# A change to a kernel

A Trainium2 kernel in Tile. Each change is traced through the code before it is run; then its result is given, and at the end why.

## The inputs

From the reference program:

~~~python
D_MODEL = 2048
BATCH = 1
SEQ = 256
DEPTH = 1
GRID_W = 64
CTX_LEN = 256
D_MIX = D_MODEL
HG_WIDTH = D_MIX // 2
HG_HEADS = 8
HG_DK = HG_WIDTH // HG_HEADS
HG_DV = HG_WIDTH // HG_HEADS
HG_CHUNK = 64
RG_WIDTH = D_MIX - HG_WIDTH
RG_BLOCKS = 8
RG_BW = RG_WIDTH // RG_BLOCKS
RG_CONV = 4
RG_C = 8.0
FFN_CONV = 3
D_FF = 11 * D_MODEL // 4
N_PROJ = 5 * HG_WIDTH + 2 * RG_WIDTH
EPS = 1e-6
kernel_name = "hybrid_hgrn2_rglru_dit_trunk"
_first_inputs = setup_inputs
_narrow_inputs = setup_inputs
~~~

The reference program's inputs, by name, type and shape:

~~~text
x: float32 [1, 256, 2048]
c: float32 [1, 2048]
ctx: float32 [1, 256, 2048]
c_ctx: float32 [2048]
w_mod: float32 [1, 2048, 12288]
b_mod: float32 [1, 12288]
norm_g: float32 [1, 4, 2048]
w_in: float32 [1, 2048, 7168]
hg_lower_bounds: float32 [1, 2, 1024]
hg_norm_g: float32 [1, 1024]
rg_conv_w: float32 [1, 4, 1024]
rg_conv_b: float32 [1, 1024]
rg_wa: float32 [1, 2, 8, 128, 128]
rg_ba: float32 [1, 2, 1024]
rg_wx: float32 [1, 2, 8, 128, 128]
rg_bx: float32 [1, 2, 1024]
rg_lambda: float32 [1, 2, 1024]
w_out: float32 [1, 2048, 2048]
ffn_w_up: float32 [1, 2048, 11264]
ffn_conv_w: float32 [1, 3, 11264]
ffn_conv_b: float32 [1, 11264]
ffn_w_down: float32 [1, 5632, 2048]
~~~

## The kernel

This version passes the check below.

~~~python
from contextlib import ExitStack
import numpy as np
import concourse.bass as bass
import concourse.tile as tile
from concourse import mybir
from concourse._compat import with_exitstack
F32 = mybir.dt.float32
F32R = mybir.dt.float32r
U8 = mybir.dt.uint8
AF = mybir.ActivationFunctionType
OP = mybir.AluOpType
PSUM = bass.MemoryType.PSUM
D = 2048
KC = D // 128
T = 256
NH = 8
DFF = 11 * D // 4
NJ = DFF // 128
GW = 64
GR = T // GW
EPS = 1e-6
_SM = {}
_off = 0
for _n, _w in (("c", 32), ("g", 64), ("bm", 96), ("lb", 16), ("hg", 8), ("cw", 32), ("cb", 8),
               ("ba", 16), ("bx", 16), ("lam", 16), ("fw", 3 * 2 * NJ), ("fb", 2 * NJ)):
    _SM[_n] = _off
    _off += _w
SMALL = _off
EARLY = [("rx", 0), ("rx", 1), ("rx", 2), ("zf", 0), ("zb", 0), ("v", 0)]
ORDER = [("q", 0), ("zf", 1), ("zb", 1), ("rx", 3), ("v", 1), ("q", 1),
         ("zf", 2), ("zb", 2), ("rg", 0), ("rx", 4), ("v", 2), ("q", 2),
         ("zf", 3), ("zb", 3), ("rg", 1), ("rx", 5), ("v", 3), ("q", 3),
         ("zf", 4), ("zb", 4), ("rg", 2), ("v", 4), ("q", 4),
         ("zf", 5), ("zb", 5), ("rg", 3), ("v", 5), ("q", 5),
         ("zf", 6), ("zb", 6), ("rg", 4), ("rx", 6), ("v", 6), ("q", 6),
         ("zf", 7), ("zb", 7), ("rg", 5), ("v", 7), ("q", 7),
         ("rx", 7), ("g", 0), ("g", 1), ("g", 2), ("rg", 6), ("g", 3), ("g", 4), ("g", 5), ("rg", 7), ("g", 6), ("g", 7)]
BASE = {"q": 0, "zf": 8, "zb": 16, "v": 24, "g": 32, "rx": 40, "rg": 48}
@with_exitstack
def dit_block_kernel(
    ctx: ExitStack,
    tc: tile.TileContext,
    small: bass.AP,
    xs: bass.AP,
    xr: bass.AP,
    rows: bass.AP,
    wmod: bass.AP,
    wearly: bass.AP,
    win: bass.AP,
    wout: bass.AP,
    wup: bass.AP,
    wdn: bass.AP,
    wgate: bass.AP,
    ident_d: bass.AP,
    masks_d: bass.AP,
    sel_d: bass.AP,
    out: bass.AP,
):
    nc = tc.nc
    ctx.enter_context(tc.manual_schedule())
    pe, act, dve, pool = nc.tensor, nc.scalar, nc.vector, nc.gpsimd
    def sub(t, off, dims):
        return bass.AP(tensor=t.tensor, offset=t.offset + off, ap=[list(t.ap[0])] + dims)
    cp = ctx.enter_context(tc.tile_pool(name="cp", bufs=1))
    wp = ctx.enter_context(tc.tile_pool(name="wp", bufs=1))
    mp = ctx.enter_context(tc.tile_pool(name="mp", bufs=2))
    psm = ctx.enter_context(tc.tile_pool(name="psm", bufs=3, space=PSUM))
    psl = ctx.enter_context(tc.tile_pool(name="psl", bufs=2, space=PSUM))
    pss = ctx.enter_context(tc.tile_pool(name="pss", bufs=1, space=PSUM))
    psx = ctx.enter_context(tc.tile_pool(name="psx", bufs=1, space=PSUM))
    def mbank():
        return psm.tile([128, 512], F32, name="mb", tag="mb")
    def lbank():
        return psl.tile([128, 512], F32, name="lv", tag="lv")
    turn = {"s": 0}
    def sbank(which=None):
        if which is None:
            which = turn["s"] = 1 - turn["s"]
        return pss.tile([128, 512], F32, name="sd", tag=f"sd{which}")
    def xbank():
        return psx.tile([128, 512], F32, name="xb", tag="xb")
    sm = cp.tile([128, SMALL], F32, name="sm")
    nc.sync.dma_start(sm, small)
    def P(name, k=0, n=1):
        o = _SM[name] + k
        return sm[:, o:o + n]
    ident = cp.tile([128, 128], F32, name="ident")
    masks = cp.tile([128, 7, 128], U8, name="masks")
    sel = cp.tile([4, 2], F32, name="sel")
    ones = cp.tile([128, 1], F32, name="ones")
    dve.memset(ones, 1.0)
    entries = []
    gens = []
    halves = []
    fetched, ring = {}, {}
    state = {"next": 0, "split": 0, "fetch": 0}
    H = 1024
    LATER = object()
    BACK = ("rg_all", "mod2_all", "mod2_sum", "norms", "mix_gen", "transposes", "gate2", "second_norm", "gate_rows",
            "first_norm")
    RING = 3
    DEPTH = 5
    LEAD = 4
    def add_entry(**e):
        e["half0"] = len(halves)
        e["nh"] = e.get("nh", 2)
        halves.extend((len(entries), h) for h in range(e["nh"]))
        entries.append(e)
    def fetch(upto=None):
        while state["fetch"] < (upto or len(entries)):
            j = state["fetch"]
            if j >= RING:
                e = entries[j - RING]
                if state["next"] <= j - RING if e["nh"] == 0 else state["split"] < e["half0"] + e["nh"]:
                    return
            fetched[j] = wp.tile([128, D], F32, name="wf", tag="wf", bufs=RING)
            n = entries[j]["nh"] * H or D
            nc.sync.dma_start(fetched[j][:, :n], entries[j]["src"])
            state["fetch"] += 1
    def split_to(k, lo=dve):
        while state["split"] <= min(k, len(halves) - 1):
            j, h = halves[state["split"]]
            if j not in fetched:
                return
            wh = wp.tile([128, H], F32R, name="wh", tag="wh", bufs=DEPTH)
            wl = wp.tile([128, H], F32R, name="wl", tag="wl", bufs=DEPTH)
            w = fetched[j][:, h * H:(h + 1) * H]
            if entries[j].get("hi") == "dve":
                dve.tensor_copy(wh, w)
            else:
                act.activation(wh, w, AF.Copy)
            lo.tensor_tensor(wl, w, wh.bitcast(F32), op=OP.subtract)
            ring[state["split"]] = (wh, wl)
            state["split"] += 1
            fetch()
    def step(which=None):
        later = []
        for g in which or list(gens):
            try:
                if next(g) is LATER:
                    later.append(g)
            except StopIteration:
                gens.remove(g)
        for g in later:
            try:
                next(g)
            except StopIteration:
                gens.remove(g)
    def alive(*names):
        return [g for g in gens if g.__name__ in names]
    def drain():
        while gens:
            step()
    def run(upto):
        while state["next"] < upto:
            i = state["next"]
            e = entries[i]
            for name in e.get("after", ()):
                while alive(name):
                    step(alive(name))
            for c in range(e["nt"]):
                split_to(e["half0"] + c * e["nh"] // e["nt"] + LEAD)
                if "pre" in e:
                    e["pre"](c)
                step()
                e["mm"](c, (lambda h: ring[e["half0"] + h]) if e["nh"] else fetched[i])
            if e.get("done"):
                e["done"]()
            state["next"] += 1
            fetch()
    def run_group(n):
        i = state["next"]
        ps = [entries[i + b]["view"]() for b in range(n)]
        for kc in range(KC):
            for b in range(n):
                k = entries[i + b]["half0"]
                entries[i + b]["mmk"](ps[b], kc, lambda h: ring[k + h], kc)
        for b in range(n):
            entries[i + b]["done"]()
        state["next"] += n
    def tasks_after(gen):
        gens.insert(sum(g.__name__ not in BACK for g in gens), gen)
    def add_s1(src, h, n, after, view=None, hi="act", order=range(KC)):
        box = {}
        nt = n // 128
        per = KC // nt
        def start():
            box["ps"] = mbank()[:, :n] if view is None else view()
            return box["ps"]
        def mmk(ps, kc, get, i):
            wh, wl = get(kc // 8)
            w = slice(kc % 8 * 128, (kc % 8 + 1) * 128)
            hh, hl = h["hh"][:, kc, :n], h["hl"][:, kc, :n]
            pe.matmul(ps, wh[:, w], hh, start=(i == 0), stop=False)
            pe.matmul(ps, wh[:, w], hl, start=False, stop=False)
            pe.matmul(ps, wl[:, w], hh, start=False, stop=(i == KC - 1))
        def mm(c, get):
            if c == 0:
                start()
            for i in range(c * per, (c + 1) * per):
                mmk(box["ps"], order[i], get, i)
        def done():
            g = after(box["ps"])
            if g is not None:
                tasks_after(g)
        add_entry(src=src, nt=nt, mm=mm, mmk=mmk, view=start, done=done, hi=hi)
    pre = ExitStack()
    hp = tc.tile_pool(name="hp", bufs=1, side="right")
    hpool = hp.__enter__()
    h1 = {"hh": hpool.tile([128, KC, 512], F32R, name="hh"), "hl": hpool.tile([128, KC, 512], F32R, name="hl")}
    lp_ = tc.tile_pool(name="oyp", bufs=1)
    oyp = lp_.__enter__()
    oy = oyp.tile([128, KC, T], F32, name="oy")
    ot, yt = oy[:, :NH, :], oy[:, NH:, :]
    tp = pre.enter_context(tc.tile_pool(name="tp", bufs=1))
    xt = [oy.rearrange("p (k a) t -> p k (a t)", a=2), tp.tile([128, KC // 2, 512], F32, name="xt")]
    def xk(kc, n=1):
        h, k = divmod(kc, KC // 2)
        return xt[h][:, k:k + n, :] if n > 1 else xt[h][:, k, :]
    mod1 = {}
    def add_mod1(g, q, after, whole):
        rows = 2 if whole else 4
        def mm(c, get):
            if q == 0:
                mod1["ps"] = sbank(g // 4)
            ps = mod1["ps"][0:rows, :]
            for k in range(4):
                if whole:
                    pe.matmul(ps, cs[:, :, 4 * q + k], get[:, k * 512:(k + 1) * 512],
                              start=(q == 0 and k == 0), stop=(q == 3 and k == 3))
                    continue
                wh, wl = get(k // 2)
                cc = c4[:, 4 * q + k, :]
                s = slice(k % 2 * 512, (k % 2 + 1) * 512)
                pe.matmul(ps, cc, wh[:, s], start=(q == 0 and k == 0), stop=False)
                pe.matmul(ps, cc, wl[:, s], start=False, stop=(q == 3 and k == 3))
        def done():
            if q == 3:
                tasks_after(after(mod1["ps"], sel if rows == 4 else ident[0:2, 0:2]))
        add_entry(src=wmod[g, q], nt=1, nh=0 if whole else 2, mm=mm, done=done)
    s1 = cp.tile([128, 2, KC], F32, name="s1")
    sh1 = cp.tile([128, 2, KC], F32, name="sh1")
    def mod1_sums(ps, sel):
        n = sel.shape[0]
        sb = tp.tile([4, 512], F32, name="msb", tag="msb", bufs=2)[0:n, :]
        act.activation(sb, ps[0:n, :], AF.Copy)
        yield
        yield
        for j in range(4):
            pe.matmul(ps[:, 2 * j:2 * j + 2], sb[:, j * 128:(j + 1) * 128], sel, start=True, stop=True)
        yield
        return ps[:, 0:8].rearrange("p (j w) -> p w j", w=2)
    def mod1_shift(g):
        def gen(ps, sel):
            v = yield from mod1_sums(ps, sel)
            b = P("bm", 4 * g, 4)[:, None, :].to_broadcast([128, 2, 4])
            dve.tensor_tensor(sh1[:, :, 4 * g:4 * g + 4], v, b, op=OP.add)
        return gen
    def mod1_scale(g):
        def h1_gen(ps, sel):
            v = yield from mod1_sums(ps, sel)
            b = P("bm", 16 + 4 * g, 4)[:, None, :].to_broadcast([128, 2, 4])
            g0 = P("g", 4 * g, 4)[:, None, :].to_broadcast([128, 2, 4])
            d = s1[:, :, 4 * g:4 * g + 4]
            dve.tensor_tensor(d, v, b, op=OP.add)
            dve.scalar_tensor_tensor(d, d, 1.0, g0, op0=OP.add, op1=OP.mult)
            yield
            while not xdone:
                yield
            for kc in range(4 * g, 4 * g + 4):
                f = tp.tile([128, 512], F32, name="hf", tag="hf", bufs=2)
                for w in range(2):
                    t = slice(w * 256, (w + 1) * 256)
                    act.activation(h1["hh"][:, kc, t], xk(kc)[:, t], AF.Identity,
                                   bias=sh1[:, w, kc:kc + 1], scale=s1[:, w, kc:kc + 1])
                    (pool if 0 < g < 3 else dve).tensor_scalar(
                        f[:, t], xk(kc)[:, t], s1[:, w, kc:kc + 1], sh1[:, w, kc:kc + 1], op0=OP.mult, op1=OP.add)
                dve.tensor_tensor(h1["hl"][:, kc, :], f, h1["hh"][:, kc, :].bitcast(F32), op=OP.subtract)
                if kc % 2:
                    yield
        return h1_gen
    early = {}
    rgsrc, raws = {}, {}
    def add_early(g, third):
        def mm(c, get):
            wh, wl = get(0)
            b = 2 * third + c
            if g == 0:
                early[b] = (mbank, mbank, mbank, lbank, lbank, xbank)[b]()
            for k in range(4):
                kc = 4 * g + k
                w = slice(c * 512 + k * 128, c * 512 + (k + 1) * 128)
                pe.matmul(early[b], wh[:, w], h1["hh"][:, kc, :], start=(kc == 0), stop=False)
                pe.matmul(early[b], wh[:, w], h1["hl"][:, kc, :], start=False, stop=False)
                pe.matmul(early[b], wl[:, w], h1["hh"][:, kc, :], start=False, stop=(kc == KC - 1))
        def done():
            if g == 3:
                for b in range(2 * third, 2 * third + 2):
                    name, i = EARLY[b]
                    tasks_after(rx_raw(i, early[b]) if name == "rx" else raw(name, early[b]))
        add_entry(src=wearly[g, third], nt=2, nh=1, mm=mm, done=done, after=("h1_gen",))
    due = iter((14, 16, 18, 22, 24, 26, 29, 31, 32, 32, 32, 32))
    todo = [(g, third) for g in range(4) for third in range(3)]
    n = next(due)
    for i in range(32):
        g, q = divmod(i, 4)
        g, kind = divmod(g, 2)
        add_mod1(4 * kind + g, q, (mod1_shift, mod1_scale)[kind](g), i < 12)
        while todo and n == i + 1:
            add_early(*todo.pop(0))
            n = next(due, None)
    n_start = len(entries)
    afters = {
        "rx": lambda b, ps: rx_raw(b, ps), "rg": lambda b, ps: rgate_gen(b, ps), "zf": lambda h, ps: z_gen(h, 0, ps),
        "zb": lambda h, ps: z_gen(h, 1, ps), "v": lambda h, ps: v_gen(h, ps), "q": lambda h, ps: q_gen(h, ps),
        "g": lambda h, ps: g_gen(h, ps)}
    for i, (name, b) in enumerate(ORDER):
        add_s1(win[i], h1, 512 if name in ("rx", "zf", "zb", "v") else 256,
               lambda ps, name=name, b=b: afters[name](b, ps), hi="dve" if name == "rg" else "act")
    n_close = len(entries) - 2
    n_g = len(entries)
    mix = {}
    last = [0, 1, 2, 3, 4, 5, 8, 9, 10, 11, 12, 13, 14, 15, 6, 7]
    for n in range(KC):
        add_s1(wout[n], mix, 256, lambda ps, n=n: out_gen(n, ps), order=last if n == 0 else range(KC))
    n_out = len(entries)
    h2 = {}
    upbox = {}
    def up_view(j, half):
        def f():
            upbox[j, half] = (mbank, lbank)[half]()[:, :T + 2]
            return upbox[j, half]
        return f
    for j in range(NJ):
        add_s1(wup[j], h2, T + 2, lambda ps: None, view=up_view(j, 0))
        add_s1(wup[NJ + j], h2, T + 2, lambda ps, j=j: up_gen(j), view=up_view(j, 1))
    n_up = len(entries)
    dn = {}
    def down_mm(half, kc, tb, wh, wl):
        ah, al = dn[half * NJ + kc]
        t = slice(tb * 128, (tb + 1) * 128)
        for a, w, first, last in ((ah, wh, True, False), (ah, wl, False, False), (al, wh, False, True)):
            for n in range(2):
                s = slice(n * 512, (n + 1) * 512)
                pe.matmul(dn["ps" + str(half)][tb * 2 + n], a[:, t], w[:, s],
                          start=(kc == 0 and first), stop=(kc == NJ - 1 and last))
    def add_down(half, u):
        def mm(c, get):
            kc = 2 * u + c
            if u == 0 and c == 0:
                dn["ps" + str(half)] = [lbank(), lbank(), sbank(), sbank()] if half == 0 else \
                    [xbank(), mbank(), mbank(), mbank()]
            last = u >= NJ // 2 - 2 and half == 1
            if not last:
                for tb in range(2):
                    down_mm(half, kc, tb, *get(c))
                dn.pop(half * NJ + kc)
            elif u == NJ // 2 - 2:
                dn["w", c] = get(c)
            else:
                for k in range(4):
                    down_mm(half, NJ - 4 + k, c, *(dn["w", k] if k < 2 else get(k - 2)))
                tasks_after(down_gen(1, [2 * c, 2 * c + 1]))
        def pre(c):
            k = half * NJ + 2 * u + c + 2
            if k < 2 * NJ:
                act_split(k)
        def done():
            if u == NJ // 2 - 1:
                if half == 0:
                    tasks_after(down_gen(0, range(4)))
        add_entry(src=wdn[half, u], nt=2, mm=mm, done=done, pre=pre)
    for half in range(2):
        for u in range(NJ // 2):
            add_down(half, u)
    nc.sync.dma_start(sel, sel_d)
    fetch()
    def load_x(q):
        nc.sync.dma_start(xk(4 * q, 4), xs[:, 4 * q:4 * q + 4, :])
    load_x(0)
    nc.sync.dma_start(ident, ident_d)
    mf32 = tp.tile([128, 7 * 128], F32, name="mf32")
    cs = cp.tile([128, 2, KC], F32, name="cs")
    c4 = cp.tile([128, KC, 4], F32R, name="c4")
    sg = tp.tile([128, 32], F32, name="csg")
    act.activation(sg, P("c", 0, 32), AF.Sigmoid)
    dve.tensor_tensor(cs.rearrange("p w k -> p (w k)"), sg, P("c", 0, 32), op=OP.mult)
    cv = cs.rearrange("p w k -> p k w")
    c4v = c4.rearrange("p k (w s) -> p k w s", s=2)
    act.activation(c4v[:, :, :, 0], cv, AF.Copy)
    dve.tensor_tensor(c4v[:, :, :, 1], cv, c4v[:, :, :, 0].bitcast(F32), op=OP.subtract)
    lb = cp.tile([128, 2 * NH], F32, name="lb")
    oml = cp.tile([128, 2 * NH], F32, name="oml")
    sp4, sp8 = P("c", 0, 16), P("c", 16, 16)
    def gate_consts():
        ss_ = tp.tile([128, 16], F32, name="lbs")
        se = tp.tile([128, 16], F32, name="lbe")
        sr = tp.tile([128, 16], F32, name="lbr")
        la = tp.tile([128, 16], F32, name="la")
        lu = tp.tile([128, 16], F32, name="lu")
        lz = tp.tile([128, 16], F32, name="lz")
        lp = tp.tile([128, 16], F32, name="lp")
        lam = P("lam", 0, 16)
        act.activation(la, lam, AF.Abs)
        act.activation(lu, la, AF.Sigmoid, scale=-1.0)
        dve.tensor_tensor(ss_, P("lb", 0, 16), P("lb", 0, 16), op=OP.subtract)
        yield
        act.activation(se, ss_, AF.Exp)
        dve.tensor_scalar(lz, lu, -1.0, 2.0, op0=OP.mult, op1=OP.add)
        dve.reciprocal(lz, lz)
        dve.tensor_tensor(lz, lz, lu, op=OP.mult)
        dve.tensor_tensor(lu, lz, lz, op=OP.mult)
        yield
        dve.reciprocal(sr, se)
        dve.tensor_tensor(se, se, sr, op=OP.mult)
        dve.tensor_tensor(lb, se, se, op=OP.subtract)
        dve.tensor_scalar(oml, lb, -1.0, 1.0, op0=OP.mult, op1=OP.add)
        yield
        dve.tensor_scalar(lp, lu, 2.0 / 17, 2.0 / 15, op0=OP.mult, op1=OP.add)
        for m in (13, 11, 9, 7, 5, 3, 1):
            dve.tensor_tensor(lp, lp, lu, op=OP.mult)
            dve.tensor_scalar(lp, lp, 2.0 / m, None, op0=OP.add)
            if m % 4 == 1:
                yield
        dve.tensor_tensor(lp, lp, lz, op=OP.mult)
        dve.tensor_scalar(la, lam, -1.0, 0.0, op0=OP.mult, op1=OP.max)
        dve.tensor_tensor(lp, lp, la, op=OP.add)
        dve.tensor_scalar(sp4, lp, 4.0, None, op0=OP.mult)
        dve.tensor_scalar(sp8, lp, -8.0, None, op0=OP.mult)
    dummy = cp.tile([128, 1], F32, name="dummy")
    def sqrt_table():
        act.activation(dummy, ones, AF.Sqrt)
    def rsqrt(dst, src, scale, t1, t2):
        dve.tensor_scalar(t1, src, scale, EPS, op0=OP.mult, op1=OP.add)
        act.activation(t2, t1, AF.Sqrt)
        dve.reciprocal(dst, t2)
        dve.tensor_tensor(t2, dst, dst, op=OP.mult)
        dve.scalar_tensor_tensor(t2, t2, -0.5, t1, op0=OP.mult, op1=OP.mult)
        dve.scalar_tensor_tensor(dst, t2, 1.5, dst, op0=OP.add, op1=OP.mult)
    rq = cp.tile([128, 3, 16], F32, name="rq")
    def token_sums(sqs, nb, bank=sbank):
        ps = bank()
        for b in range(nb):
            for i, sq in enumerate(sqs):
                pe.matmul(ps[:, b:b + 1], sq[:, b * 128:(b + 1) * 128], ones,
                          start=(i == 0), stop=(i == len(sqs) - 1))
        return ps[:, :nb]
    def spread(cols, nb, bank=sbank):
        ps = bank()
        for b in range(nb):
            pe.matmul(ps[:, b * 128:(b + 1) * 128], cols[:, b:b + 1].to_broadcast([128, 128]), ident,
                      start=True, stop=True)
        return ps[:, :nb * 128]
    xdone = []
    def first_norm():
        qs = tp.tile([128, 2, 512], F32, name="qs0")
        for q in range(4):
            if q < 3:
                load_x(q + 1)
            for i in range(4 * q, 4 * q + 4, 2):
                sq = tp.tile([128, 2, 512], F32, name="sq", tag="sq", bufs=2)
                act.activation(sq, xk(i, 2), AF.Square)
                if i:
                    dve.tensor_tensor(qs, qs, sq, op=OP.add)
                else:
                    dve.tensor_copy(qs, sq)
            yield
        dve.tensor_tensor(qs[:, 0, :], qs[:, 0, :], qs[:, 1, :], op=OP.add)
        nc.sync.dma_start(mf32, masks_d)
        yield
        yield
        sums = token_sums([qs[:, 0, :]], 4, lbank)
        yield
        c = rq[:, :, 0:4]
        rsqrt(c[:, 0, :], sums, 1.0 / D, c[:, 1, :], c[:, 2, :])
        yield
        pb = spread(c[:, 0, :], 4, lbank)
        yield
        rb0 = tp.tile([128, 512], F32, name="rb0")
        act.activation(rb0, pb, AF.Copy)
        for kc in range(KC):
            pool.tensor_tensor(xk(kc), xk(kc), rb0, op=OP.mult)
        xdone.append(1)
        yield from gate_consts()
    gens.append(first_norm())
    oyf = oy.rearrange("p k t -> p (k t)")
    def raw(name, ps):
        o = {"zf": 0, "zb": 512, "v": 1024}[name]
        act.activation(oyf[:, o:o + 512], ps, AF.Copy)
        raws[name] = oyf[:, o:o + 512]
        return
        yield
    fdone = set()
    def rx_raw(b, ps):
        if b < 7:
            o = {0: 8, 1: 6, 2: 14, 3: 12, 4: 6, 5: 14, 6: 6}[b] * T
            t = oyf[:, o:o + 512]
        else:
            while NH - 1 not in fdone:
                yield
            t = hq.tile([128, 2, 512], F32, name="f", tag="f", bufs=1)[:, 0, :]
        act.activation(raster(t[:, :T]), colmaj(ps[:, :T]), AF.Copy)
        act.activation(t[:, T:], ps[:, T:], AF.Copy)
        rgsrc[b] = t
    def raster(t):
        return t.rearrange("p (r w) -> p w r", r=GR)
    def colmaj(t):
        return t.rearrange("p (w r) -> p w r", r=GR)
    run(n_start)
    while alive("gen", "h1_gen", "raw", "rx_raw"):
        step()
    pool.tensor_copy(masks.rearrange("p l t -> p (l t)"), mf32)
    pre.close()
    gg1 = cp.tile([128, KC], F32, name="gg1")
    s2 = cp.tile([128, KC], F32, name="s2")
    sh2 = cp.tile([128, KC], F32, name="sh2")
    mod2 = {}
    def mod2_fetch(u):
        g, kc = divmod(u, KC)
        if 8 + g < 24 and u not in mod2:
            mod2[u] = mp.tile([128, 512], F32, name="wm", tag="wm", bufs=5)
            nc.sync.dma_start(mod2[u], wmod[8 + g, kc // 4][:, (kc % 4) * 512:(kc % 4 + 1) * 512])
    def mod2_acc(g, acc):
        for kc in range(KC):
            u = KC * g + kc
            for ahead in range(5):
                mod2_fetch(u + ahead)
            w = mod2.pop(u)
            cc = cs[:, 0, kc:kc + 1]
            if kc == 0:
                dve.tensor_scalar(acc, w, cc, None, op0=OP.mult)
            else:
                dve.scalar_tensor_tensor(acc, w, cc, acc, op0=OP.mult, op1=OP.add)
            yield
    def mod2_gen():
        for g in range(12):
            acc = mp.tile([128, 512], F32, name="macc", tag="macc", bufs=2)
            yield from mod2_acc(g, acc)
            gens.append(mod2_sum(g, acc))
    def mod2_sum(g, acc):
        yield
        yield
        yield
        ps = xbank()
        for j in range(4):
            pe.matmul(ps[:, j:j + 1], acc[:, j * 128:(j + 1) * 128], ones, start=True, stop=True)
        v = rq[:, g % 2, 8:12]
        act.activation(v, ps[:, 0:4], AF.Copy)
        yield
        kind, k0 = divmod(g, 4)
        k0 *= 4
        d = (gg1, sh2, s2)[kind][:, k0:k0 + 4]
        dve.tensor_tensor(d, v, P("bm", 32 + 4 * g, 4), op=OP.add)
        if kind == 0:
            dve.tensor_tensor(d, d, P("g", 16 + k0, 4), op=OP.mult)
        if kind == 2:
            dve.scalar_tensor_tensor(d, d, 1.0, P("g", 32 + k0, 4), op0=OP.add, op1=OP.mult)
    def mod2_all():
        g = mod2_gen()
        due = 0.0
        while True:
            i = state["next"]
            due += 1.2 if i < n_g - NH else 0.4 if i < n_g else 1.0
            while due >= 1:
                due -= 1
                try:
                    next(g)
                except StopIteration:
                    return
            yield
    ssq = cp.tile([128, 2 * NH], F32, name="ssq")
    hp2_cm = tc.tile_pool(name="hp2", bufs=1, side="right")
    hq = hp2_cm.__enter__()
    pc = hq.tile([128, 2, T], F32, name="pc")
    pool.memset(pc, 1.0)
    wgs = {}
    def wg_fetch(b):
        if b < NH:
            wgs[b] = hq.tile([128, 4, 128], F32, name="wg", tag="wg")
            nc.sync.dma_start(wgs[b], wgate[b])
    ydone = set()
    def rg_all():
        for b in range(NH):
            while b not in rgsrc:
                yield
            yield from rg_chain(b, rgsrc[b].rearrange("p (a t) -> p a t", a=2))
            ydone.add(b)
            wg_fetch(b + 1)
    def rg_chain(b, x):
        xc = hq.tile([128, 2, T], F32, name="xc", tag="xc")
        dve.tensor_scalar(xc, x, P("cw", 16 + b), P("cb", b), op0=OP.mult, op1=OP.add)
        for j, o, i in ((0, slice(2, T), slice(0, T - 2)), (1, slice(1, T), slice(0, T - 1)),
                        (3, slice(0, T - 1), slice(1, T))):
            dve.scalar_tensor_tensor(xc[:, :, o], x[:, :, i], P("cw", 8 * j + b), xc[:, :, o], op0=OP.mult, op1=OP.add)
            if j == 0:
                yield
        yield
        yield
        xf = xc.rearrange("p a t -> p (a t)")
        for d in range(2):
            k = 8 * d + b
            r, iv, th, t = (hq.tile([128, 512], F32, name=n, tag=n) for n in ("r", "iv", "th", "t"))
            for w, dst, bn in ((0, r, "ba"), (1, iv, "bx")):
                pg = sbank()
                pe.matmul(pg, wgs[b][:, 2 * d + w, :], xf, start=True, stop=True)
                act.activation(dst, pg, AF.Sigmoid, bias=P(bn, k))
            yield
            act.activation(th, r, AF.Tanh, scale=sp4[:, k:k + 1])
            act.activation(r, r, AF.Exp, scale=sp8[:, k:k + 1])
            pool.tensor_tensor(iv, iv, xf, op=OP.mult)
            yield
            pool.tensor_scalar(r, r, 0.5, 0.5, op0=OP.mult, op1=OP.add)
            yield
            dve.scalar_tensor_tensor(t, th, 1.0, r, op0=OP.add, op1=OP.mult)
            dve.scalar_tensor_tensor(r, t, 2.0, r, op0=OP.subtract, op1=OP.mult)
            dve.tensor_scalar(t, r, -2.0, -1.0, op0=OP.mult, op1=OP.add)
            yield
            act.activation(th, th, AF.Sqrt)
            pool.tensor_tensor(r, r, iv, op=OP.mult)
            yield
            dve.scalar_tensor_tensor(th, th, -2.0, r, op0=OP.mult, op1=OP.mult)
            if d == 0:
                dve.tensor_tensor_scan(r[:, T:], t[:, T:], th[:, T:], 0.0, op0=OP.mult, op1=OP.add)
                dve.tensor_tensor_scan(yt[:, b, :], t[:, :T], th[:, :T], r[:, 511:512], op0=OP.mult, op1=OP.add)
            else:
                dve.tensor_tensor_scan(r[:, ::-1], t[:, ::-1], th[:, ::-1], 0.0, op0=OP.mult, op1=OP.add)
            yield
        pool.tensor_tensor(yt[:, b, :], yt[:, b, :], r[:, :T], op=OP.add)
    def rgate_gen(b, ps):
        while b not in ydone:
            yield
        gl = cp.tile([128, T], F32, name="gl", tag="gl", bufs=1)
        act.activation(raster(gl), colmaj(ps), AF.Gelu_apprx_tanh)
        yield
        pool.tensor_tensor(yt[:, b, :], yt[:, b, :], gl, op=OP.mult)
    wg_fetch(0)
    gens.append(rg_all())
    gens.append(mod2_all())
    hd = {}
    def z_gen(h, d, ps):
        if d == 0:
            hd[h] = {"f": hq.tile([128, 2, 512], F32, name="f", tag="f", bufs=1) if h else
                     oyf[:, :1024].rearrange("p (a t) -> p a t", a=2),
                     "k": hq.tile([128, 2, 512], F32, name="k", tag="k", bufs=2)}
        f, k = hd[h]["f"], hd[h]["k"]
        act.activation(k[:, d, :], ps, AF.Sigmoid, scale=-1.0)
        act.activation(f[:, d, :], ps, AF.Sigmoid)
        yield
        o, l = oml[:, 8 * d + h:8 * d + h + 1], lb[:, 8 * d + h:8 * d + h + 1]
        dve.tensor_scalar(f[:, d, :], f[:, d, :], o, l, op0=OP.mult, op1=OP.add)
        dve.tensor_scalar(k[:, d, :], k[:, d, :], o, None, op0=OP.mult)
    def v_gen(h, ps):
        if h:
            vt = hq.tile([128, 512], F32, name="vt", tag="vt")
            act.activation(vt, ps, AF.Copy)
            yield
        else:
            vt = ps
        pt = xbank()
        for j in range(4):
            pe.transpose(pt[:, j * 128:(j + 1) * 128], vt[:, j * 128:(j + 1) * 128], ident)
        v = hq.tile([128, 4, 128], F32, name="v", tag="v", bufs=2)
        act.activation(v.rearrange("p a b -> p (a b)"), pt, AF.Copy)
        hd[h]["v"] = v
    gens.append(z_gen(0, 0, raws["zf"]))
    gens.append(z_gen(0, 1, raws["zb"]))
    gens.append(v_gen(0, raws["v"]))
    def q_gen(h, ps):
        while h and h - 1 in hd:
            yield
        q = hq.tile([128, T], F32, name="q", tag="q")
        act.activation(q, ps, AF.Silu)
        yield from tree(h, q)
    def tree(h, q):
        f, k, v = hd[h]["f"], hd[h]["k"], hd[h]["v"]
        qa = hq.tile([128, 2, T], F32, name="qa", tag="qa")
        ks = hq.tile([128, T], F32, name="ks", tag="kc", bufs=3)
        ad = hq.tile([128, 2, 128], F32, name="ad", tag="ad")
        dve.tensor_tensor(ks, k[:, 0, :T], k[:, 1, :T], op=OP.add)
        dve.tensor_tensor(qa, f[:, :, :T], q[:, None, :].to_broadcast([128, 2, T]), op=OP.mult)
        dve.tensor_tensor_scan(pc[:, 0, T - 2::-1], f[:, 0, 511:T:-1], ones.to_broadcast([128, T - 1]), 1.0,
                               op0=OP.mult, op1=OP.mult)
        dve.tensor_tensor_scan(pc[:, 1, 1:], f[:, 1, T:511], ones.to_broadcast([128, T - 1]), 1.0, op0=OP.mult, op1=OP.mult)
        pool.tensor_tensor(k[:, :, T:], k[:, :, T:], pc, op=OP.mult)
        yield
        yield
        bank = lbank()
        for b in range(2):
            s = slice(b * 128, (b + 1) * 128)
            pe.matmul(bank[:, s], ks[:, s], q[:, s], start=True, stop=True)
        tt, ts = f, 512
        kc, qc = {}, {}
        def join(i):
            dve.copy_predicated(ad, masks[:, i:i + 1, :].to_broadcast([128, 2, 128]), levs.pop(i))
        levs = {}
        for i in range(10):
            hh = 1 << i
            n = T // (2 * hh)
            if 1 < i < 9:
                if i % 2:
                    bank = lbank()
                o = (i + 1) % 2 * T
                for b in range(2):
                    s = slice(b * 128, (b + 1) * 128)
                    pe.matmul(bank[:, o + b * 128:o + (b + 1) * 128], kc[i - 2][:, s], qc[i - 2][:, s],
                              start=True, stop=True)
                levs[i - 2] = bank[:, o:o + T].rearrange("p (a b) -> p a b", a=2)
                if i == 2:
                    first = bank[:, 0:T]
            if i == 3:
                act.activation(ad.rearrange("p a b -> p (a b)"), first, AF.Copy)
            elif i % 2 and i > 3:
                join(i - 4)
                join(i - 3)
            if i < 7:
                kv = sub(k, 0, [[2 * hh, n], [512 + hh, 2], [1, hh]])
                qv = sub(qa, hh, [[2 * hh, n], [T - hh, 2], [1, hh]])
                kc[i] = hq.tile([128, T], F32, name="kc", tag="kc", bufs=3)
                qc[i] = hq.tile([128, T], F32, name="qc", tag="qc", bufs=3)
                for dst, src in ((kc[i], kv), (qc[i], sub(qa, T, [[2 * hh, n], [hh - T, 2], [1, hh]]))):
                    act.activation(dst.rearrange("p (n a i) -> p n a i", a=2, i=hh), src, AF.Copy)
                yield LATER
                if i == 3:
                    join(0)
                pool.tensor_tensor(kv, kv, sub(tt, 1, [[2, n], [ts - 1, 2], [0, hh]]), op=OP.mult)
                dve.tensor_tensor(qv, qv, sub(tt, 0, [[2, n], [ts + 1, 2], [0, hh]]), op=OP.mult)
                tn = hq.tile([128, 2, n], F32, name=f"tn{i}", tag=f"tn{i % 2}")
                dve.tensor_tensor(tn, sub(tt, 0, [[ts, 2], [2, n]]), sub(tt, 1, [[ts, 2], [2, n]]), op=OP.mult)
                tt, ts = tn, n
                fdone.add(h)
            if i == 9:
                lev2 = lbank()
                pe.matmul(lev2[:, 0:128], k[:, 0, 0:128], qa[:, 0, 128:T], start=True, stop=True)
                pe.matmul(lev2[:, 128:T], k[:, 1, 128:T], qa[:, 1, 0:128], start=True, stop=True)
            yield
        ax = q.rearrange("p (a b) -> p a b", a=2)
        act.activation(ax.rearrange("p a b -> p (a b)"), lev2[:, :T], AF.Copy)
        qv = sub(qa, 128, [[T - 128, 2], [1, 128]])
        dve.tensor_tensor(qv, qv, sub(tt, 0, [[ts + 1, 2], [0, 128]]), op=OP.mult)
        yield
        pcx = lbank()
        for s in range(2):
            for d in range(2):
                pe.matmul(pcx[:, s * T:(s + 1) * T], k[:, d, T + s * 128:T + (s + 1) * 128], qa[:, d, :],
                          start=(d == 0), stop=(d == 1))
        ac = qa
        act.activation(ac.rearrange("p a b -> p (a b)"), pcx, AF.Copy)
        yield
        po = lbank()[:, :T]
        for b in range(2):
            t = slice(b * 128, (b + 1) * 128)
            for i, (vi, m) in enumerate(((2, ac[:, 0, t]), (3, ac[:, 1, t]), (b, ad[:, b, :]), (1 - b, ax[:, 1 - b, :]))):
                pe.matmul(po[:, t], v[:, vi, :], m, start=(i == 0), stop=(i == 3))
        act.activation(ot[:, h, :], po, AF.Copy)
        sq = qa[:, 0, :]
        act.activation(sq, po, AF.Square)
        yield
        pq = lbank()
        for b in range(2):
            pe.matmul(pq[:, b:b + 1], sq[:, b * 128:(b + 1) * 128], ones, start=True, stop=True)
        dve.tensor_copy(ssq[:, 2 * h:2 * h + 2], pq[:, 0:2])
        del hd[h]
        hdone.add(h)
    def head_norm(h0, n):
        s = slice(2 * h0, 2 * (h0 + n))
        rsqrt(rso[:, s], ssq[:, s], 1.0 / 128, rq[:, 0, s], rq[:, 1, s])
    rso = cp.tile([128, 2 * NH], F32, name="rso")
    def g_gen(h, ps):
        sg = cp.tile([128, T], F32, name="gl", tag="gl", bufs=1)
        act.activation(sg, ps, AF.Silu)
        while h not in normed:
            yield
        dve.scalar_tensor_tensor(ot[:, h, :], ot[:, h, :], P("hg", h), sg, op0=OP.mult, op1=OP.mult)
        pb = spread(rso[:, 2 * h:2 * h + 2], 2)
        dve.tensor_tensor(ot[:, h, :], ot[:, h, :], pb, op=OP.mult)
    normed, hdone = set(), set()
    def norms():
        while NH - 2 not in hdone:
            yield
        yield
        head_norm(0, NH - 1)
        normed.update(range(NH - 1))
        while NH - 1 not in hdone:
            yield
        yield
        head_norm(NH - 1, 1)
        normed.add(NH - 1)
    gens.append(norms())
    run(n_close)
    while alive("q_gen", "norms", "rg_all", "rgate_gen", "rx_raw"):
        step()
    hp2_cm.__exit__(None, None, None)
    mix_cm = tc.tile_pool(name="mixp", bufs=1)
    mixp = mix_cm.__enter__()
    mix["hh"] = mixp.tile([128, KC, T], F32R, name="mh")
    mix["hl"] = mixp.tile([128, KC, T], F32R, name="ml")
    def mix_split(k):
        a, b = (raster, colmaj) if k < NH else ((lambda x: x), (lambda x: x))
        hi, lo, v = a(mix["hh"][:, k, :]), a(mix["hl"][:, k, :]), b(oy[:, k, :])
        act.activation(hi, v, AF.Copy)
        (pool if k % 3 == 1 else dve).tensor_tensor(lo, v, hi.bitcast(F32), op=OP.subtract)
    def mix_gen():
        for k in (0, 1, 2, 3, 4, 5, 8, 9, 10, 11, 12, 13, 14, 15):
            mix_split(k)
            if k % 4 == 3:
                yield
    gens.append(mix_gen())
    run(n_g)
    while alive("g_gen", "mix_gen"):
        step()
    mix_split(6)
    mix_split(7)
    hp.__exit__(None, None, None)
    def transposes():
        for tb in range(2):
            for q in range(4):
                pt = sbank()
                for j in range(4):
                    pe.transpose(pt[:, j * 128:(j + 1) * 128], x1[:, 4 * q + j, tb * 128:(tb + 1) * 128], ident)
                act.activation(x1t[:, tb, q * 512:(q + 1) * 512], pt, AF.Copy)
                yield
    def act_split(k):
        kc = k % NJ
        ah, al = (ap_.tile([128, T], F32R, name=n, tag=n, bufs=4) for n in ("ah", "al"))
        act.activation(ah, actt[:, kc, :], AF.Copy)
        dve.tensor_tensor(al, actt[:, kc, :], ah.bitcast(F32), op=OP.subtract)
        dn[k] = (ah, al)
    def up_gen(j):
        while not normed2:
            yield
        t = upp.tile([128, 2, T], F32, name="ut", tag="ut", bufs=2)
        u = mp.tile([128, 512], F32, name="macc", tag="macc", bufs=2).rearrange("p (w t) -> p w t", w=2)
        b = upp.tile([128, 2, 2], F32, name="ub", tag="ub", bufs=2)
        for w in range(2):
            ch = w * NJ + j
            p = upbox.pop((j, w))
            dve.tensor_tensor(u[:, w, :], p[:, :T], rb2, op=OP.mult)
            dve.tensor_scalar(b[:, w, 0:1], p[:, T:T + 1], -1.0, None, op0=OP.mult)
            dve.scalar_tensor_tensor(b[:, w, 1:2], b[:, w, 0:1], fws[:, ch:ch + 1], P("fb", ch), op0=OP.mult, op1=OP.add)
            act.activation(t[:, w, :], u[:, w, :], AF.Identity, bias=b[:, w, 1:2], scale=P("fw", 2 * NJ + ch))
        yield
        for w in range(2):
            ch = w * NJ + j
            dve.scalar_tensor_tensor(t[:, w, 1:], u[:, w, :T - 1], P("fw", ch), t[:, w, 1:], op0=OP.mult, op1=OP.add)
            dve.scalar_tensor_tensor(t[:, w, :T - 1], u[:, w, 1:], P("fw", 4 * NJ + ch), t[:, w, :T - 1],
                                     op0=OP.mult, op1=OP.add)
            e = t[:, w, 0::T - 1]
            w02 = sub(sm, _SM["fw"] + ch, [[4 * NJ, 2]])
            dve.scalar_tensor_tensor(e, w02, b[:, w, 0:1], e, op0=OP.mult, op1=OP.add)
        yield
        act.activation(t[:, 0, :], t[:, 0, :], AF.Gelu_apprx_tanh)
        pool.tensor_tensor(actt[:, j, :], t[:, 0, :], t[:, 1, :], op=OP.mult)
    xq = ctx.enter_context(tc.tile_pool(name="xq", bufs=1, side="right"))
    h2_cm = tc.tile_pool(name="h2p", bufs=1, side="right")
    h2p = h2_cm.__enter__()
    x1 = xq.tile([128, KC, T], F32, name="x1")
    nc.sync.dma_start(x1, xr)
    op_cm = tc.tile_pool(name="op", bufs=1, side="right")
    opp = op_cm.__enter__()
    mg = oy
    sacc = opp.tile([128, T], F32, name="sacc")
    sqs = {}
    def out_gen(n, ps):
        sqs[n] = opp.tile([128, T], F32, name="sqm", tag="sqm", bufs=2) if n else sacc
        act.activation(sqs[n], ps, AF.Square)
        if 0 < n < KC - 1:
            pool.tensor_tensor(sacc, sacc, sqs[n], op=OP.add)
        if n == KC - 1:
            sqrt_table()
        act.activation(mg[:, n, :], ps, AF.Identity, scale=gg1[:, n:n + 1])
        return
        yield
    run(n_out)
    fws = masks.rearrange("p l t -> p (l t)").bitcast(F32)[:, :2 * NJ]
    pool.tensor_tensor(fws, P("fw", 0, 2 * NJ), P("fw", 2 * NJ, 2 * NJ), op=OP.add)
    pool.tensor_tensor(fws, fws, P("fw", 4 * NJ, 2 * NJ), op=OP.add)
    pool.tensor_scalar(fws, fws, -1.0, None, op0=OP.mult)
    h2["hh"] = h2p.tile([128, KC, T + 2], F32R, name="h2h")
    h2["hl"] = h2p.tile([128, KC, T + 2], F32R, name="h2l")
    drain()
    rb = opp.tile([128, T], F32, name="rb2")
    c = rq[:, :, 0:2]
    rsqrt(c[:, 0, :], token_sums([sacc, sqs[KC - 1]], 2), 1.0 / D, c[:, 1, :], c[:, 2, :])
    pb = spread(c[:, 0, :], 2)
    v = sh2[:, :, None].to_broadcast([128, KC, 2])
    act.activation(h2["hh"][:, :, T:], v, AF.Copy)
    split_to(entries[n_out + 2]["half0"], lo=pool)
    act.activation(rb, pb, AF.Copy)
    def residual(eng, ks):
        s = slice(ks[0], ks[-1] + 1)
        eng.tensor_tensor(mg[:, s, :], mg[:, s, :], rb[:, None, :].to_broadcast([128, len(ks), T]), op=OP.mult)
        eng.tensor_tensor(x1[:, s, :], x1[:, s, :], mg[:, s, :], op=OP.add)
    def scaled(ks):
        for n in ks:
            act.activation(h2["hh"][:, n, :T], x1[:, n, :], AF.Identity, scale=s2[:, n:n + 1])
            dve.scalar_tensor_tensor(h2["hl"][:, n, :T], x1[:, n, :], s2[:, n:n + 1],
                                     h2["hh"][:, n, :T].bitcast(F32), op0=OP.mult, op1=OP.subtract)
    residual(dve, range(0, 1))
    residual(pool, range(11, 16))
    residual(dve, range(1, 3))
    dve.tensor_tensor(h2["hl"][:, :, T:], v, h2["hh"][:, :, T:].bitcast(F32), op=OP.subtract)
    scaled(range(0, 1))
    residual(dve, range(3, 7))
    scaled(range(1, 3))
    residual(dve, range(7, 11))
    scaled(range(3, 16))
    for ks in (range(0, 4), range(4, 8), range(8, 12), range(12, 16)):
        s = slice(ks[0], ks[-1] + 1)
        act.activation(mg[:, s, :], x1[:, s, :], AF.Square)
        if ks[0]:
            pool.tensor_tensor(mg[:, 0:4, :], mg[:, 0:4, :], mg[:, s, :], op=OP.add)
    qs = mp.tile([128, 512], F32, name="macc", tag="macc", bufs=2)
    pool.tensor_tensor(qs, mg[:, 0:2, :].rearrange("p k t -> p (k t)"), mg[:, 2:4, :].rearrange("p k t -> p (k t)"),
                       op=OP.add)
    normed2 = []
    def second_norm():
        yield
        yield
        c = rq[:, :, 2:4]
        rsqrt(c[:, 0, :], token_sums([qs[:, :T], qs[:, T:]], 2), 1.0 / D, c[:, 1, :], c[:, 2, :])
        yield
        act.activation(rb2, spread(c[:, 0, :], 2), AF.Copy)
        normed2.append(1)
    gens.append(second_norm())
    run_group(2)
    rb2 = cp.tile([128, T], F32, name="gl", tag="gl", bufs=1)
    op_cm.__exit__(None, None, None)
    mix_cm.__exit__(None, None, None)
    lp_.__exit__(None, None, None)
    ap_ = ctx.enter_context(tc.tile_pool(name="ap", bufs=1, reuse_waits="tile"))
    x1t = ap_.tile([128, 2, D], F32, name="x1t")
    actt = ap_.tile([128, NJ, T], F32, name="actt")
    x1f = x1.rearrange("p k t -> p (k t)")
    gacc = x1f[:, :D]
    up_cm = tc.tile_pool(name="upp", bufs=1, reuse_waits="tile")
    upp = up_cm.__enter__()
    gens.append(transposes())
    run(n_out + 12)
    def gate2():
        due = 0.0
        for g in range(4):
            for _ in mod2_acc(12 + g, gacc[:, g * 512:(g + 1) * 512]):
                due += 2.0
                while due >= 1:
                    due -= 1
                    yield
    gens.append(gate2())
    run(n_up - 2)
    act_split(0)
    act_split(1)
    run(n_up)
    drain()
    up_cm.__exit__(None, None, None)
    h2_cm.__exit__(None, None, None)
    dp = ctx.enter_context(tc.tile_pool(name="dp", bufs=1, reuse_waits="tile"))
    gt = dp.tile([128, D], F32, name="gt")
    yg = dp.tile([128, 2, D], F32, name="yg")
    gr = yg[:, 1, :]
    st, f2, f1 = rso[:, 0:8], rso[:, 8:12].rearrange("p (t n) -> p t n", t=2), rso[:, 12:14]
    def gate_rows():
        nc.sync.dma_start(gt, rows[0:1, :].to_broadcast([128, D]))
        nc.sync.dma_start(gr, rows[1:2, :].to_broadcast([128, D]))
        yield
        for n in range(4):
            s = slice(n * 512, (n + 1) * 512)
            ps = mbank()
            pe.matmul(ps, ones.to_broadcast([128, 128]), gacc[:, s], start=True, stop=True)
            dve.tensor_tensor(gt[:, s], ps, gt[:, s], op=OP.add)
            dve.tensor_tensor(gt[:, s], gt[:, s], gr[:, s], op=OP.mult)
            yield
    def down_gen(half, which):
        for i in which:
            ps = dn["ps" + str(half)][i]
            tb, n = divmod(i, 2)
            s = slice(half * 1024 + n * 512, half * 1024 + (n + 1) * 512)
            k = tb * 4 + half * 2 + n
            dve.tensor_tensor(yg[:, tb, s], ps, gt[:, s], op=OP.mult)
            if half == 0:
                yield
            sq = dp.tile([128, 512], F32, name="sqd", tag="sqd", bufs=2)
            act.activation(sq, ps, AF.Square, accum_out=st[:, k:k + 1])
        if half == 1:
            final(which[0] // 2)
    def final(tb):
        dve.tensor_tensor(f2[:, tb, :], st[:, 4 * tb:4 * tb + 2], st[:, 4 * tb + 2:4 * tb + 4], op=OP.add)
        dve.tensor_tensor(f1[:, tb:tb + 1], f2[:, tb, 0:1], f2[:, tb, 1:2], op=OP.add)
        k = slice(4 + tb, 5 + tb)
        rsqrt(rq[:, 0, k], f1[:, tb:tb + 1], 1.0 / D, rq[:, 1, k], rq[:, 2, k])
        for n in (3, 0, 1, 2):
            s = slice(n * 512, (n + 1) * 512)
            if n == 3:
                act.activation(yg[:, tb, s], yg[:, tb, s], AF.Identity, scale=rq[:, 0, k])
                pool.tensor_tensor(yg[:, tb, s], yg[:, tb, s], x1t[:, tb, s], op=OP.add)
            else:
                dve.scalar_tensor_tensor(yg[:, tb, s], yg[:, tb, s], rq[:, 0, k], x1t[:, tb, s],
                                         op0=OP.mult, op1=OP.add)
        for n in (0, 1, 2, 3):
            s = slice(n * 512, (n + 1) * 512)
            (nc.sync, act)[n % 2].dma_start(out[tb * 128:(tb + 1) * 128, s], yg[:, tb, s])
    sqrt_table()
    gens.append(gate_rows())
    run(len(entries))
    drain()
def _cols(a):
    a = np.asarray(a)
    return a.reshape(-1, 128).T
def _blocks(w):
    k, n = w.shape
    return w.reshape(k // 128, 128, n // 128, 128).transpose(2, 1, 0, 3).reshape(n // 128, 128, k)
def _layout(i):
    x = i["x"][0]
    cm = x.reshape(GR, GW, D).transpose(1, 0, 2).reshape(T, D)
    tok = np.concatenate([cm, i["ctx"][0]], axis=0)
    chan = lambda a: a.reshape(a.shape[0], KC, 128).transpose(2, 1, 0)
    small = np.concatenate([
        _cols(i["c"]), _cols(i["c_ctx"]), _cols(i["norm_g"]), _cols(i["b_mod"]), _cols(i["hg_lower_bounds"]),
        _cols(i["hg_norm_g"]), _cols(i["rg_conv_w"]), _cols(i["rg_conv_b"]), _cols(i["rg_ba"]),
        _cols(i["rg_bx"]), _cols(i["rg_lambda"]), _cols(i["ffn_conv_w"]), _cols(i["ffn_conv_b"])], axis=1)
    wmod = i["w_mod"][0].reshape(4, 4, 128, 24, 512).transpose(3, 0, 2, 1, 4).reshape(24, 4, 128, 2048)
    wdn = i["ffn_w_down"][0].reshape(NJ // 2, 2, 128, 2, 1024).transpose(3, 0, 2, 1, 4).reshape(2, NJ // 2, 128, 2048)
    wg = np.stack([i["rg_wa"][0], i["rg_wx"][0]], axis=1)
    wgate = wg.transpose(2, 3, 0, 1, 4).reshape(NH, 128, 4, 128)
    t = np.arange(128)
    xor = t[:, None] ^ t[None, :]
    masks = np.stack([(xor >= (1 << k)) & (xor < (2 << k)) for k in range(7)], axis=1)
    masks = masks.astype(np.float32).reshape(128, 7 * 128)
    win = _blocks(i["w_in"][0])
    we = np.stack([win[BASE[n] + b] for n, b in EARLY]).reshape(3, 2, 128, 4, 512)
    wearly = we.transpose(3, 0, 2, 1, 4).reshape(4, 3, 128, 1024)
    win = win[[BASE[n] + b for n, b in ORDER]]
    sel = np.array([[1, 0], [1, 0], [0, 1], [0, 1]], np.float32)
    rows = np.concatenate([i["b_mod"][:, 5 * D:], i["norm_g"][:, 3]], axis=0)
    return dict(
        small=small, xs=chan(tok), xr=chan(x), rows=rows, wmod=wmod, wearly=wearly, win=win,
        wout=_blocks(i["w_out"][0]), wup=_blocks(i["ffn_w_up"][0]), wdn=wdn, wgate=wgate,
        ident=np.eye(128, dtype=np.float32), masks=masks, sel=sel)
_INS = ["small", "xs", "xr", "rows", "wmod", "wearly", "win", "wout", "wup", "wdn", "wgate", "ident", "masks", "sel"]
def kernel(**inputs):
    import concourse.bacc as _bacc
    import concourse.tile as _tile
    from concourse import mybir as _mybir
    from concourse.bass_utils import run_bass_kernel_spmd as _run
    laid = _layout({k: np.asarray(v) for k, v in inputs.items()})
    nc = _bacc.Bacc("TRN2", target_bir_lowering=False, num_devices=1)
    arrays, args = {}, []
    for name in _INS:
        a = np.ascontiguousarray(laid[name])
        arrays[f"in_{name}_dram"] = a
        args.append(nc.dram_tensor(f"in_{name}_dram", a.shape, _mybir.dt.from_np(a.dtype), kind="ExternalInput").ap())
    args.append(nc.dram_tensor("out_0_dram", (T, D), _mybir.dt.float32, kind="ExternalOutput").ap())
    with _tile.TileContext(nc) as tc:
        dit_block_kernel(tc, *args)
    r = _run(nc, [arrays], core_ids=[0])
    return r.results[0]["out_0_dram"].reshape(1, T, D)
~~~

## The check

Each version is built for the chip and then run in the instruction-level simulator with its race detector on. The run must end, and the outputs must be finite and agree with the reference within bounds. A version can fail by a data race, a semaphore race, a deadlock, NaN or inf, wrong values, a read of memory that it has not written, or a refusal by the build. The simulator fills memory that was never written with NaN and refuses most reads of bytes that still belong to an earlier tile. Tile gives a tile its slot at its first write; tiles of one tag take their slots in the order in which the code first writes them, while other ready work may be reordered; a deadlock over slots is found when the kernel is built.

## Change 1, to the kernel above

~~~diff
--- before.py
+++ after.py
@@ -99,8 +99,8 @@
     BACK = ("rg_all", "mod2_all", "mod2_sum", "norms", "mix_gen", "transposes", "gate2", "second_norm", "gate_rows",
             "first_norm")
     RING = 3
-    DEPTH = 5
-    LEAD = 4
+    DEPTH = 4
+    LEAD = 2
     def add_entry(**e):
         e["half0"] = len(halves)
         e["nh"] = e.get("nh", 2)
@@ -560,7 +560,7 @@
         due = 0.0
         while True:
             i = state["next"]
-            due += 1.2 if i < n_g - NH else 0.4 if i < n_g else 1.0
+            due += 1.25 if i < n_g - NH else 0.3 if i < n_g else 1.0
             while due >= 1:
                 due -= 1
                 try:
@@ -594,15 +594,23 @@
             dve.scalar_tensor_tensor(xc[:, :, o], x[:, :, i], P("cw", 8 * j + b), xc[:, :, o], op0=OP.mult, op1=OP.add)
             if j == 0:
                 yield
-        yield
-        yield
         xf = xc.rearrange("p a t -> p (a t)")
+        xh, xl, wh, wl = (hq.tile([128, 512], F32R, name=n, tag=n) for n in ("xh", "xl", "gh", "gl"))
+        wg = wgs[b].rearrange("p a n -> p (a n)")
+        for hi, lo, v in ((wh, wl, wg), (xh, xl, xf)):
+            act.activation(hi, v, AF.Copy)
+            pool.tensor_tensor(lo, v, hi.bitcast(F32), op=OP.subtract)
+        yield
+        yield
         for d in range(2):
             k = 8 * d + b
             r, iv, th, t = (hq.tile([128, 512], F32, name=n, tag=n) for n in ("r", "iv", "th", "t"))
             for w, dst, bn in ((0, r, "ba"), (1, iv, "bx")):
                 pg = sbank()
-                pe.matmul(pg, wgs[b][:, 2 * d + w, :], xf, start=True, stop=True)
+                c = slice((2 * d + w) * 128, (2 * d + w + 1) * 128)
+                pe.matmul(pg, wh[:, c], xh, start=True, stop=False)
+                pe.matmul(pg, wh[:, c], xl, start=False, stop=False)
+                pe.matmul(pg, wl[:, c], xh, start=False, stop=True)
                 act.activation(dst, pg, AF.Sigmoid, bias=P(bn, k))
             yield
             act.activation(th, r, AF.Tanh, scale=sp4[:, k:k + 1])
@@ -884,7 +892,7 @@
     pb = spread(c[:, 0, :], 2)
     v = sh2[:, :, None].to_broadcast([128, KC, 2])
     act.activation(h2["hh"][:, :, T:], v, AF.Copy)
-    split_to(entries[n_out + 2]["half0"], lo=pool)
+    split_to(entries[n_out + 2]["half0"] - 1, lo=pool)
     act.activation(rb, pb, AF.Copy)
     def residual(eng, ks):
         s = slice(ks[0], ks[-1] + 1)
~~~

### Trace

1. The diff, hunk by hunk.
 - `DEPTH` 5→4 and `LEAD` 4→2: tags "wh" and "wl" in pool wp (each [128,1024] F32R, 4096 B per partition), and how far `split_to` runs ahead in `run`.
 - `due += 1.25 ... 0.3 ... 1.0`: pace of `mod2_all`, touching tags "wm" and "macc", `xbank`, `gg1`, `sh2` and `s2`.
 - `rg_chain`: four new [128,512] F32R tiles in hq (tags xh, xl, gh, gl), ACT and Pool splits of `wgs[b]` and `xf`, and three F32R matmuls per `pg` in place of one F32 matmul.
 - `split_to(entries[n_out + 2]["half0"] - 1, lo=pool)`: one half fewer before `run_group(2)`.

2. Does a ring of 4 deadlock in `run`? Half k can take a slot at its first write once the halves up to half k-4 are used. `split_to(e["half0"] + c * e["nh"] // e["nt"] + LEAD)` comes before `mm(c)`.
 - For a 512-wide entry (nt=4, nh=2) the offsets are 0,0,1,1, so the highest halves are half0+2 at c=0 and half0+3 at c=2. These need the slots of half0-2 and half0-1, both belonging to the previous entry, whose matmuls are already emitted.
 - For nt=2, nh=2 the offsets are 0,1 and the result is the same.
 - For mod1 entries with nt=1 the highest is half0+2, which covers both halves read by `get(k // 2)`.
 - For early entries with nh=1, nt=2 the offset is always 0. Half half0+2 reuses half0-2, already used.
 No write needs a slot whose reader is emitted later.

3. Is every half present in `ring` when it is read? Output entry n=0 uses `last`, so c=0 handles i=0..7 with kc up to 9, reading half 1. Half0+2 is already split at c=0, so half0+1 exists. Entries 0 to 11 have nh=0, and `split_to(2)` asks for halves 0..2 of entry 12 onward; it returns at `if j not in fetched`. Tile 12 passes `state["next"] <= j - RING` once next is 10, that is after entry 9. Entry 12 then splits halves 0, 1 and 2, since splitting entry 12 calls `fetch()` and entry 13 needs only next > 10. Closed.

4. Can the shorter lead starve `fetch`? At entry i, half 0 of entry i+1 is wanted, and fetching i+1 requires entry i-2 fully split, which it is since it has run. For nh=1, half half0+2 may lie in entry i+2, needing entry i-1 split; that also holds. The condition before "wf" reuse still demands all halves of entry j-3 split, so its readers are emitted before the DMA that takes the slot.

5. The down projection holds weights over two entries. NJ=44, so u=20 stores `dn["w", c] = get(c)` and u=21 reads them with `get(k - 2)`. Call the last four halves h0..h3. At u=20, c=1 the split reaches half0+3 = h3, which takes the slot of the previous entry's second half, already used. Nothing comes after h3 (`min(k, len(halves) - 1)`), so h0 keeps its slot through u=21. Exactly four live halves fit in four slots.

6. `run_group(2)` calls no `split_to`, and its kc loop interleaves both entries, so all four halves must exist and be live. `entries[n_out + 2]["half0"] - 1` is the group's half0+3. The last output entry at c=1 had split to its half0+3, which is group half 1; the new call adds halves 2 and 3. Their slots belonged to the last output entry's two halves, consumed in `run(n_out)`. Had the old argument been kept, a fifth half would have wanted group half 0's slot before its matmuls; the `- 1` removes that. Entry n_out+1 is fetched because n_out-2 is split.

7. Space in the hq phase: wp loses 2 × 4096 = 8192 B per partition; hq gains 4 × 2048 = 8192 B. The sum over both sides is unchanged while hq is open, and every other phase is 8192 B smaller. Closed.

8. New operands in `rg_chain`. `act.activation(hi, v, AF.Copy)` reads `wg`, the [128,4,128] tile flattened to 512, and `xf`. `pool.tensor_tensor(lo, v, hi.bitcast(F32), ...)` touches SBUF only, which suits GpSimd (the Trainium skill, PSUM page, bars it from PSUM). The first read of `wgs[b]` follows its DMA in `wg_fetch(b)`. `xc` is entirely written by the first `tensor_scalar` before the taps. Both come before the splits, so no unwritten byte is read. Writing F32R from Pool is a form already used in `mix_split` when `k % 3 == 1`.

9. Slice check: previously `wgs[b][:, 2 * d + w, :]`; now columns `(2 * d + w) * 128` onward. For d=0, w=0 this is 0:128; d=0, w=1 is 128:256; d=1, w=1 is 384:512. It is the same block of the flattened tile. The local names `wh`, `wl` and `c` shadow nothing used later in `rg_chain`: `xf`, `k`, `w`, `r`, `iv`, `th` and `t` are untouched. The inner `n` is confined to a generator expression.

10. Accumulation: `start=True, stop=False`, then two with `start=False`, the last `stop=True`, all into one `pg` of 512 fp32 columns, one bank. The Trainium skill's PSUM page says that the first matmul must clear the has_written bits and the rest add; nothing else is emitted into the bank between them. `sbank()` alternates sd0 and sd1 as before, and the sigmoid read follows in emission, so the next writer of that tag waits for it. The product dropped is lo×lo, the same one that `mmk` drops; the error stays small.

11. Single-buffered xh, xl, gh, gl: `rg_all` runs the chains one after another with `yield from`. The writes for b+1 are emitted after all 12 matmuls of b, so the waits point backward only. `wg_fetch(b + 1)` comes after the chain, and the tile's readers (ACT, Pool) are already emitted. The tag "gl" also exists in cp, but that is another pool, and slots are shared only within one pool.

12. The pace of mod2. ORDER has 50 entries: 26 with nt=4 and 24 with nt=2, 152 steps. The last eight (g2, rg6, g3, g4, g5, rg7, g6, g7) are 16 steps at 0.3; the other 136 at 1.25 give 170 advances. `gg1` needs groups 0..3, 64 advances, and is ready long before `out_gen`. Twelve groups need 192: 170 + about 5 + 32 from the outputs exceeds that, and `drain()` runs before `sh2` and `s2` are read in any case.

13. "macc" with two buffers: acc g+2 must not be written before `mod2_sum(g)` emits its matmuls, which happens about four steps after group g ends. A group of 16 advances at 1.25 takes about 13 steps. Closed. "wm" still has five tiles live at most.

14. Weighing: the riskiest accesses are the four live halves of `run_group` and the held weights at u=20 and 21. The first closes on the `- 1` in `split_to`, the second on `LEAD = 2` with `min(k, len(halves) - 1)`. The new F32R split has written sources, legal engines and balanced space. No fault was found, so the forecast is that the version passes. The residual risk is an unseen builder rule.

Verdict before the run: it passes the check (chance of passing: 91 in 100).

### Result

The version passed the check.

## Why change 1 passed

A near version deadlocked:

~~~text
DeadlockException: Deadlock detected!
Tile wh_7563 (needed by I-7565, InstActivation from kernel.py::131) is waiting for a slot of tag 'wh' (without tag= or offset=, a tile's tag is its name) of pool 'wp' (bufs=4); all of that tag's slots are held by wh_7465, wh_7498, wh_7553, wh_7557.
Tile wf_7734 (needed by I-7735, InstDMACopy from kernel.py::118) is waiting for a slot of tag 'wf' (without tag= or offset=, a tile's tag is its name) of pool 'wp' (bufs=3); all of that tag's slots are held by wf_7439, wf_7502, wf_7561.
If the tiles on a line above must be live at the same time, raise bufs= for their tag or give some of them another tag.
[cut]
~~~

From that version to this one:

~~~diff
--- before.py
+++ after.py
@@ -561,5 +561,5 @@
         while True:
             i = state["next"]
-            due += 1.2 if i < n_g - NH else 0.4 if i < n_g else 1.0
+            due += 1.25 if i < n_g - NH else 0.3 if i < n_g else 1.0
             while due >= 1:
                 due -= 1
@@ -595,7 +595,12 @@
             if j == 0:
                 yield
-        yield
-        yield
         xf = xc.rearrange("p a t -> p (a t)")
+        xh, xl, wh, wl = (hq.tile([128, 512], F32R, name=n, tag=n) for n in ("xh", "xl", "gh", "gl"))
+        wg = wgs[b].rearrange("p a n -> p (a n)")
+        for hi, lo, v in ((wh, wl, wg), (xh, xl, xf)):
+            act.activation(hi, v, AF.Copy)
+            pool.tensor_tensor(lo, v, hi.bitcast(F32), op=OP.subtract)
+        yield
+        yield
         for d in range(2):
             k = 8 * d + b
@@ -603,5 +608,8 @@
             for w, dst, bn in ((0, r, "ba"), (1, iv, "bx")):
                 pg = sbank()
-                pe.matmul(pg, wgs[b][:, 2 * d + w, :], xf, start=True, stop=True)
+                c = slice((2 * d + w) * 128, (2 * d + w + 1) * 128)
+                pe.matmul(pg, wh[:, c], xh, start=True, stop=False)
+                pe.matmul(pg, wh[:, c], xl, start=False, stop=False)
+                pe.matmul(pg, wl[:, c], xh, start=False, stop=True)
                 act.activation(dst, pg, AF.Sigmoid, bias=P(bn, k))
             yield
@@ -885,5 +893,5 @@
     v = sh2[:, :, None].to_broadcast([128, KC, 2])
     act.activation(h2["hh"][:, :, T:], v, AF.Copy)
-    split_to(entries[n_out + 2]["half0"], lo=pool)
+    split_to(entries[n_out + 2]["half0"] - 1, lo=pool)
     act.activation(rb, pb, AF.Copy)
     def residual(eng, ks):
~~~

The tight place is `run_group(2)`. It calls no `split_to`, and its `kc` loop interleaves two up entries. Their four halves must therefore all be split beforehand and stay live together, which is exactly `DEPTH = 4`. The last output entry already split the group's second half, because at `c == 1` it asks for its own `half0` + 1 + `LEAD` = `half0` + 3. The call `split_to(entries[n_out + 2]["half0"] - 1, lo=pool)` adds only the third and fourth, whose slots come from output halves already multiplied.

The near version passes `entries[n_out + 2]["half0"]`. That splits a fifth half, which wants the slot of the group's first half, whose readers are emitted only later in `run_group(2)`. The message shows this state: `wh_7563` waits while four `wh` tiles hold all of `bufs=4`. The `wf` line likely follows from it, since a fetched tile waiting for that split cannot be released. Of the differing lines only the `- 1` alters how many halves are requested there. The old `DEPTH = 5` had a fifth slot for this half.

Elsewhere, `run` reaches at most `half0` + 3 in an entry with two halves, and the halves displaced are already used. The F32R split in `rg_chain` adds four 2048 B tiles, equal to the 8192 B freed in `wp`. The rule is the code's slot count, confirmed by the message.

On a chip. No chip run of this version is shown, and a pass in the simulator leaves that open.

The trace in hindsight. The forecast was right. Step 6 decided it: it counted four halves needed by `run_group(2)`, found that the old argument would request a fifth, and named the slot it would want, which the near version's message bears out. One detail of step 3 is inexact, without effect on its conclusion: halves 0 and 1 are split while entry 10 runs, and half 2 while entry 11 runs, because tile 13 is fetched only by the `fetch()` after `next` becomes 11, so entry 12 finds all three ready. Recounted: 50 `ORDER` entries give 104 + 48 = 152 steps, 136 × 1.25 = 170 advances, and 12 matmuls per `rg_chain`. The pass settles the doubts on F32R writes from Pool, on space and on the held down weights of step 5, for the checker. No step rested on left-out lines; step 14 only reserved an unseen builder rule.

To carry over. When a ring of tiles is made shallower, count the tiles that must be live together at every consumer that bypasses the normal loop, and check that neither this count nor what each explicit prefetch before it asks for, on top of the tiles still live, goes beyond the ring's slots (`bufs=`).
